# Move the second-stage operand sums (S1 to S4 and their low halves) from the Vector engine to GpSimd

A Trainium2 kernel in raw Bass, reviewed for correctness before it was run.

## The reference

~~~python
import jax, jax.numpy as jnp
from jax import lax
import numpy as np
D_MODEL = 1024
BATCH = 1
SEQ = 2048
DEPTH = 1
DEC_BATCH = 8
DEC_SEQ = 8
PAST_LEN = 16384
PAGE_SIZE = 128
MIX_WIDTH = D_MODEL
CONV_WIDTH = MIX_WIDTH // 2
CONV_GROUPS = 8
CONV_K = 3
M_WIDTH = MIX_WIDTH - CONV_WIDTH
M_HEADS = 4
HEAD_DIM = M_WIDTH // M_HEADS
N_META = 16
CHUNK = 128
EPS = 1e-6
PROJ_SPLITS = [CONV_WIDTH, CONV_WIDTH, CONV_WIDTH, CONV_WIDTH,
               M_WIDTH, M_WIDTH, M_WIDTH, M_WIDTH, M_WIDTH,
               M_HEADS, M_HEADS]
PROJ_WIDTH = sum(PROJ_SPLITS)
kernel_name = 'hymba_conv_mlstm_decode_step'
def rmsnorm(x, g):
    xf = x.astype(jnp.float32)
    y = xf * lax.rsqrt(jnp.mean(xf * xf, axis=-1, keepdims=True) + EPS)
    return (y * g.astype(jnp.float32)).astype(x.dtype)
def short_conv(u, buf, w):
    T = u.shape[1]
    ucat = jnp.concatenate([buf.astype(u.dtype), u], axis=1)
    y = w[0] * ucat[:, 0:T]
    for j in range(1, CONV_K):
        y = y + w[j] * ucat[:, j:j + T]
    return y, ucat[:, -(CONV_K - 1):]
def mlstm_chunk(q, k, v, ig, lf, c_prev, n_prev, m_prev):
    L = q.shape[2]
    b = jnp.cumsum(lf, axis=-1)
    causal = jnp.tril(jnp.ones((L, L), dtype=bool))
    log_d = jnp.where(causal, b[..., :, None] - b[..., None, :] + ig[..., None, :], -jnp.inf)
    m_inter = b + m_prev[..., None]
    m_t = jnp.maximum(m_inter, jnp.max(log_d, axis=-1))
    d = jnp.exp(log_d - m_t[..., None])
    inter = jnp.exp(m_inter - m_t)
    s = jnp.einsum('bhjd,bhsd->bhjs', q, k) * d
    num = jnp.einsum('bhjs,bhsv->bhjv', s, v) + inter[..., None] * jnp.einsum('bhjd,bhdv->bhjv', q, c_prev)
    den = jnp.sum(s, axis=-1) + inter * jnp.einsum('bhjd,bhd->bhj', q, n_prev)
    h = num / jnp.maximum(jnp.abs(den), jnp.exp(-m_t))[..., None]
    m_new = m_t[..., -1]
    w_last = jnp.exp(log_d[..., -1, :] - m_new[..., None])
    decay = inter[..., -1]
    c_new = decay[..., None, None] * c_prev + jnp.einsum('bhs,bhsd,bhsv->bhdv', w_last, k, v)
    n_new = decay[..., None] * n_prev + jnp.einsum('bhs,bhsd->bhd', w_last, k)
    return h, (c_new, n_new, m_new)
def mlstm_seq(q, k, v, ig, lf, state):
    B, H, T, D = q.shape
    nf = T // CHUNK
    hs = []
    if nf > 0:
        def to_chunks(a):
            a = a[:, :, :nf * CHUNK]
            a = a.reshape(a.shape[:2] + (nf, CHUNK) + a.shape[3:])
            return jnp.moveaxis(a, 2, 0)
        def body(carry, xs):
            qc, kc, vc, ic, fc = xs
            h, new = mlstm_chunk(qc, kc, vc, ic, fc, *carry)
            return new, h
        state, hc = lax.scan(body, state, tuple(to_chunks(a) for a in (q, k, v, ig, lf)))
        hs.append(jnp.moveaxis(hc, 0, 2).reshape(B, H, nf * CHUNK, D))
    if T % CHUNK:
        s0 = nf * CHUNK
        h, state = mlstm_chunk(q[:, :, s0:], k[:, :, s0:], v[:, :, s0:], ig[:, :, s0:], lf[:, :, s0:], *state)
        hs.append(h)
    h = hs[0] if len(hs) == 1 else jnp.concatenate(hs, axis=2)
    return h, state
def mixer_layer(x, conv_buf, c0, n0, m0, lead, norm_gain, w_in, conv_w, b_igate, b_fgate, mh_norm_gain, w_out):
    B, T, _ = x.shape
    xn = rmsnorm(x, norm_gain)
    proj = jnp.einsum('btd,dp->btp', xn, w_in)
    gb, gc, hc, zc, q, k, v, o, zm, ig, fg = jnp.split(proj, np.cumsum(PROJ_SPLITS)[:-1].tolist(), axis=-1)
    yc, conv_new = short_conv(gc * hc, conv_buf, conv_w)
    y_conv = gb * yc * jax.nn.silu(zc)
    def heads(a):
        return a.astype(jnp.float32).reshape(B, T, M_HEADS, HEAD_DIM).transpose(0, 2, 1, 3)
    qh, kh, vh = heads(q), heads(k) * (HEAD_DIM ** -0.5), heads(v)
    igh = (ig + b_igate).astype(jnp.float32).transpose(0, 2, 1)
    lfh = jax.nn.log_sigmoid((fg + b_fgate).astype(jnp.float32)).transpose(0, 2, 1)
    state = (c0.astype(jnp.float32), n0.astype(jnp.float32), m0.astype(jnp.float32))
    if lead > 0:
        h_lead, state = mlstm_chunk(qh[:, :, :lead], kh[:, :, :lead], vh[:, :, :lead],
                                    igh[:, :, :lead], lfh[:, :, :lead], *state)
        h_rest, state = mlstm_seq(qh[:, :, lead:], kh[:, :, lead:], vh[:, :, lead:],
                                  igh[:, :, lead:], lfh[:, :, lead:], state)
        h = jnp.concatenate([h_lead, h_rest], axis=2)
    else:
        h, state = mlstm_seq(qh, kh, vh, igh, lfh, state)
    h = h * lax.rsqrt(jnp.mean(h * h, axis=-1, keepdims=True) + EPS)
    h = h.transpose(0, 2, 1, 3).reshape(B, T, M_WIDTH) * mh_norm_gain.astype(jnp.float32)
    y_m = (h.astype(x.dtype) * jax.nn.sigmoid(o)) * jax.nn.silu(zm)
    out = jnp.einsum('btw,wd->btd', jnp.concatenate([y_conv, y_m], axis=-1), w_out)
    c_new, n_new, m_new = state
    return x + out, (conv_new, c_new.astype(x.dtype), n_new.astype(x.dtype), m_new.astype(x.dtype))
def setup_inputs(seed: int = 0) -> dict:
    key = jax.random.key(seed)
    ks = jax.random.split(key, 16)
    f32 = jnp.float32
    return {
        'x_prompt': jax.random.normal(ks[0], (BATCH, SEQ, D_MODEL), f32),
        'x_sample': jax.random.normal(ks[1], (DEC_BATCH, DEC_SEQ, D_MODEL), f32),
        'state_conv': jax.random.normal(ks[2], (DEC_BATCH, CONV_K - 1, CONV_WIDTH), f32),
        'state_mlstm_c': 0.5 * jax.random.normal(ks[3], (DEC_BATCH, M_HEADS, HEAD_DIM, HEAD_DIM), f32),
        'state_mlstm_n': 0.5 * jax.random.normal(ks[4], (DEC_BATCH, M_HEADS, HEAD_DIM), f32),
        'state_mlstm_m': jax.random.normal(ks[5], (DEC_BATCH, M_HEADS), f32),
        'meta_tokens': jax.random.normal(ks[6], (N_META, D_MODEL), f32),
        'norm_gain': 1.0 + 0.05 * jax.random.normal(ks[7], (D_MODEL,), f32),
        'w_in': jax.random.normal(ks[8], (D_MODEL, PROJ_WIDTH), f32) * D_MODEL ** -0.5,
        'conv_w': jax.random.normal(ks[9], (CONV_K, CONV_WIDTH), f32) * CONV_K ** -0.5,
        'b_igate': 0.1 * jax.random.normal(ks[10], (M_HEADS,), f32),
        'b_fgate': jnp.linspace(3.0, 6.0, M_HEADS, dtype=f32) + 0.1 * jax.random.normal(ks[11], (M_HEADS,), f32),
        'mh_norm_gain': 1.0 + 0.05 * jax.random.normal(ks[12], (M_WIDTH,), f32),
        'w_out': jax.random.normal(ks[13], (MIX_WIDTH, D_MODEL), f32) * MIX_WIDTH ** -0.5,
        'final_norm_gain': 1.0 + 0.05 * jax.random.normal(ks[14], (D_MODEL,), f32),
    }
def reference(x_prompt, x_sample, state_conv, state_mlstm_c, state_mlstm_n, state_mlstm_m,
              meta_tokens, norm_gain, w_in, conv_w, b_igate, b_fgate, mh_norm_gain, w_out, final_norm_gain):
    weights = (norm_gain, w_in, conv_w, b_igate, b_fgate, mh_norm_gain, w_out)
    Bp = x_prompt.shape[0]
    meta = jnp.broadcast_to(meta_tokens.astype(x_prompt.dtype)[None], (Bp, N_META, D_MODEL))
    xp = jnp.concatenate([meta, x_prompt], axis=1)
    conv0 = jnp.zeros((Bp, CONV_K - 1, CONV_WIDTH), x_prompt.dtype)
    c0 = jnp.zeros((Bp, M_HEADS, HEAD_DIM, HEAD_DIM), jnp.float32)
    n0 = jnp.zeros((Bp, M_HEADS, HEAD_DIM), jnp.float32)
    m0 = jnp.zeros((Bp, M_HEADS), jnp.float32)
    xs = x_sample
    cs, ns, ms, bs = state_mlstm_c, state_mlstm_n, state_mlstm_m, state_conv
    for _ in range(DEPTH):
        xp, (conv0, c0, n0, m0) = mixer_layer(xp, conv0, c0, n0, m0, N_META, *weights)
        xs, (bs, cs, ns, ms) = mixer_layer(xs, bs, cs, ns, ms, 0, *weights)
    y_prompt = rmsnorm(xp[:, N_META:], final_norm_gain)
    y_sample = rmsnorm(xs, final_norm_gain)
    return (y_prompt, y_sample, conv0, c0, n0, m0, bs, cs, ns, ms)
_drawn_inputs = setup_inputs
def setup_inputs(seed=0):
    import zlib
    import numpy as np
    out = dict(_drawn_inputs(seed))
    spreads = {}
    factors = {'meta_tokens': 2.695, 'mh_norm_gain': 5.424}
    for name, (base, spread) in spreads.items():
        noise = np.random.default_rng([zlib.crc32(name.encode()), seed]).standard_normal(out[name].shape)
        drawn = base * np.exp(spread * noise) if base else spread * noise
        out[name] = __import__('jax').numpy.asarray(drawn.astype(out[name].dtype))
    for name, factor in factors.items():
        out[name] = (out[name] * factor).astype(out[name].dtype)
    return out
~~~

## The kernel before

This version passed the check below.

Parts that the change does not touch are left out, as marked.

~~~python
import concourse.bass as bass
from concourse import mybir
from contextlib import ExitStack
F32 = mybir.dt.float32
F16 = mybir.dt.float16
BF16 = mybir.dt.bfloat16
ALU = mybir.AluOpType
ACT = mybir.ActivationFunctionType
P = 128
D = 1024
KT = D // P
SEQ = 2048
META = 16
DB, DS = 8, 8
MIX = META + DB * DS
H = 4
CW = 512
NB, CH = 4, 4
BT = CH * P
NTOK = MIX + SEQ
EPS = 1e-6
NEG = -1.0e30
WS = 64.0
SK = float(P) ** -0.5
K, V, Q, GC, HC, GB, ZC, O, ZM = range(9)
NT = 9
TILE_COL = {GB: 0, GC: CW, HC: 2 * CW, ZC: 3 * CW, Q: 4 * CW, K: 5 * CW, V: 6 * CW, O: 7 * CW, ZM: 8 * CW}
IG_COL, FG_COL = 9 * CW, 9 * CW + H
GR = 32 + H
A_COL = 40
DV1 = P + 1
STATES_IN = DB * H + DB * 2 * H
STATES_OUT = STATES_IN + 3 * H
PARAMS = KT + 4 * H
STAGES = 3
XBUF = 3
SEGS = [(0, META)] + [(META + DS * i, DS) for i in range(DB)]
SAMPLE_ROUNDS = [(0, 3), (3, 6), (6, 8)]
UNITS = SEQ // (2 * P)
A11, A12, A22, S1, S2, S3, S4 = range(7)
YOPS = 7
B_T1, B_T2, B_T3, B_T4, B_21, B_22, B_11 = range(7)
SLAB_HIGH = {K: 0, V: 1, Q: 2, GC: 3, HC: 4, GB: 5, ZC: 6, O: 7}
SLAB_LOW = {t + 1: slab for t, slab in SLAB_HIGH.items() if t < O}
T0_PRO = 2 + 2 * CH
T1_PRO = 4
X_HALF = {HC: (3,), GB: (5,), ZC: (7,)}
X_END = {V: (0,), Q: (1,), GC: (2,), HC: (4,), GB: (6,)}
X_SQUARE = {K: 0, Q: 1, GC: 2, HC: 3}
SPLIT_AT_HALF = {Q: (4,), GC: (5,), HC: (6,), GB: (7,), ZC: (8,)}
DVE_TURN = 72
ACT_TURN = 37
def t0_uses(b, first):
    names = []
    for t in range(NT):
        names += [("mix", t)] if b == 0 else []
        names += {V: [] if first and b == 0 else ["hT"], Q: ["kT"]}.get(t, [])
        names += [("x", r) for r in X_HALF.get(t, ()) + X_END.get(t, ())] if first else []
    return names
def t1_uses(b, first):
    names = []
    for t in range(NT):
        names += {K: ["mix cols"] if b == 0 else [], Q: ["cols"]}.get(t, []) if first else []
        names += {Q: ["args"], GC: ["kv"], HC: ["score"], GB: ["num"], O: ["hT"]}.get(t, []) if b == 0 else []
        names += [("state", t - V)] if b == 1 and t in (V, Q, GC) else []
        names += {ZC: ["gates"], ZM: ["next cols"] if b == NB - 2 else []}.get(t, []) if first else []
# ... lines 67 to 80 left out
def tok0(b):
    return MIX + BT * b
def nth(g, b):
    return g * NB + b
class Order:
# ... lines 86 to 107 left out
def build(nc, x_prompt, x_sample, state_conv, state_c, state_n, state_m, meta, norm_gain, w_in, conv_w,
# ... lines 109 to 111 left out
    with ctx:
        ctx.enter_context(nc.allow_non_contiguous_dma(reason="small parameters and states"))
        def sb(name, shape, dt=F32):
            return ctx.enter_context(nc.sbuf_tensor(name, shape, dt))
        def sem(name):
            return ctx.enter_context(nc.semaphore(name))
# ... lines 118 to 123 left out
        y_ops = nc.dram_tensor("y_ops", (UNITS, H, P, YOPS * 2 * P), F16, kind="Internal").ap()
# ... lines 125 to 185 left out
        Z = [(xs[0][:, :], xs[1][:, :]), (xs[2][:, :], flat[1])]
# ... lines 187 to 192 left out
        bank = [ctx.enter_context(nc.psum_tensor(f"bank{i}", [P, BT], F32)) for i in range(8)]
        PB, T0, T1, A, S, N = bank[0:2], bank[2], bank[3], bank[4], bank[5], bank[6:8]
        T1_END = t1(H, 0, "args", False) - t1_uses(0, False).index("args")
        SMP = [T1, PB[0]]
        CHAINS = [(A, S, N[0]), (PB[0], PB[1], N[1])]
# ... lines 198 to 255 left out
        def slab_loads(slab):
            return 16 * (NT * H // STAGES) + 32 * (slab // STAGES + 1)
        def y_quarter(ap, m):
            return ap.rearrange("p (r m t) -> p r m t", r=2, m=2)[:, :, m, :]
        def products(n):
# ... lines 261 to 271 left out
        def load_states(queue, g):
            src = state_c[:, bass.ds(g, 1), :, :].rearrange("b h d v -> d (b h) v")
            queue.dma_start(cs[:, :, 0:P], src).then_inc(cs_in, 16)
        def load_rows(queue, done, at, *parts):
            for src in parts:
                queue.dma_start(prow[at:at + src.shape[0], :], src).then_inc(done, 16)
# ... lines 278 to 363 left out
        def _(pool):
# ... lines 365 to 377 left out
            def x_power(unit):
                n = MIX if unit == 0 else P
                pool.wait_ge(x_sq, unit + 1)
                pool.tensor_scalar(msx[0:n, unit:unit + 1], ssx[0:n, unit:unit + 1], 1.0 / D, EPS, ALU.mult, ALU.add).then_inc(x_ms, 1)
                pool.wait_ge(x_ms, unit + 1)
                pool.tensor_tensor(rsx[0:n, unit:unit + 1], msx[0:n, unit:unit + 1], halves[0:n, 0:1], ALU.pow).then_inc(x_rs, 1)
# ... lines 384 to 414 left out
            pool.affine_select(out=segind[:, :], in_=segind[:, :], compare_op=ALU.is_ge, fill=0.0, base=META + DS - 1,
                               pattern=[[DS, DB]], channel_multiplier=-1).then_inc(const2, 1)
            pool.wait_ge(const2, 1)
            def store_y(g, b, part):
                done, out = ((yc_low, y_out_c), (ym_low, y_out_m))[part]
                pool.wait_ge(done, nth(g, b) + 1)
                ops = y_ops[2 * b:2 * b + 2, bass.ds(g, 1), :, :].rearrange("r g p e -> p (r g) e")
                src = yst[:, part, :, :, :].rearrange("p (r m) s t -> p r (m s t)", r=2)
                if part:
                    pool.dma_start(ops[:, :, A12 * 2 * P:(A22 + 1) * 2 * P], src).then_inc(out, 16)
                else:
                    pool.dma_start(ops[:, :, 0:2 * P], src[:, :, 0:2 * P]).then_inc(out, 16)
            def store_sums(g, b):
                pool.wait_ge(y_sums_low, nth(g, b) + 1)
                dst = y_ops[2 * b:2 * b + 2, bass.ds(g, 1), :, S1 * 2 * P:].rearrange("r g p e -> p (r g) e")
                pool.dma_start(dst, ysumst[:, :, :, :, :].rearrange("p r o s t -> p r (o s t)")).then_inc(y_out_s, 16)
            def output_sums(slab):
                pool.wait_ge(w_in_s[slab % STAGES], slab_loads(slab))
                if slab > 1:
                    pool.wait_ge(wo_low, slab - 1)
                raw, sums = w_raw(slab), wtmp[slab % 2]
                b11, b12, b21, b22 = raw[:, 0, 0, :], raw[:, 0, 1, :], raw[:, 1, 0, :], raw[:, 1, 1, :]
                for op, x, y in ((B_T1, b12, b11), (B_T2, b22, sums[:, B_T1, :]), (B_T3, b22, b12), (B_T4, b21, sums[:, B_T2, :])):
                    pool.tensor_tensor(sums[:, op, :], x, y, ALU.subtract).then_inc(wo_sums, 1)
                    pool.wait_ge(wo_sums, 4 * slab + op + 1)
            def store_mixed(g, part):
                done, out = ((mx_yc_low, mx_out_c), (mx_ym_low, mx_out_m))[part]
                pool.wait_ge(done, g + 1)
                dst = y_mid[bass.ds(g + H * part, 1), :, :, 0:MIX].rearrange("k p s t -> p (k s) t")
                pool.dma_start(dst, ystm[:, part, :, :]).then_inc(out, 16)
            def pool_block(g, b, first, following=None):
                if first:
                    x_power(1 + CH * (b + 1))
                if following == "output weights":
                    output_sums(0)
                if not (first and b == 0):
                    store_y(g if b else g - 1, b - 1 if b else NB - 1, 1)
                if first:
                    for c in range(1, CH):
                        x_power(1 + CH * (b + 1) + c)
                if following == "output weights":
                    for slab in range(1, 5):
                        output_sums(slab)
                if not (first and b == 0):
                    store_sums(g if b else g - 1, b - 1 if b else NB - 1)
                if b == 0:
                    pool.wait_ge(mx_ms, g + 1)
                    pool.tensor_tensor(hm[:, 4:5], hm[:, 3:4], halves[0:MIX, 0:1], ALU.pow).then_inc(mx_rs, 1)
                    store_mixed(g, 0)
                if b == 1:
# ... lines 465 to 471 left out
                if following == "output weights":
                    output_sums(7)
                pool.wait_ge(h_ms, nth(g, b) + 1)
                pool.tensor_tensor(hrs[:, :], hms[:, :], halves[:, :], ALU.pow).then_inc(h_rs, 1)
                if b == 0:
                    store_mixed(g, 1)
                if b == NB - 1:
                    pool.wait_ge(s_free, nth(g, b) * 3 + 3)
                    pool.dma_start(c_p[0, bass.ds(g, 1), :, :].rearrange("h d v -> d (h v)"), cn[:, 0:P]).then_inc(cn_out, 16)
            for b in range(NB - 1):
                pool_block(0, b, True)
            with pool.Fori(1, H) as g:
                pool_block(g - 1, NB - 1, False)
                for b in range(NB - 1):
                    pool_block(g, b, False)
            pool_block(H - 1, NB - 1, False, "output weights")
            store_y(H - 1, NB - 1, 1)
            store_sums(H - 1, NB - 1)
            def residuals(n):
                pool.wait_ge(r_in[n % 2], 32 * (n // 2 + 1))
                pool.wait_ge(p1_copied, n + 1)
                z1, z2 = Z[n % 2]
                for part in (z1[:, BT:D], z2[:, BT:D], z2[:, 0:BT]):
                    pool.tensor_tensor(part, part, p1s[n % 2], ALU.add).then_inc(x_plus, 1)
            def b_power(tile, n):
                pool.wait_ge(b_ms, tile + 1)
                pool.tensor_tensor(rsx[0:n, tile:tile + 1], msx[0:n, tile:tile + 1], halves[0:n, 0:1], ALU.pow).then_inc(b_rs, 1)
            def store_unit(n):
                for m in (1, 0):
                    b_power(1 + 2 * n + 1 - m, P)
# ... lines 502 to 531 left out
        def _(pe):
# ... lines 533 to 770 left out
            for n in range(UNITS):
# ... lines 772 to 790 left out
                pe.wait_ge(c22_out, n + 1)
                product(n, three, S4, B_22, False)
                if n == 0:
                    pe.wait_ge(finals, 1)
# ... lines 795 to 797 left out
        def _(act):
# ... lines 799 to 845 left out
            def mixed_start(g, b, t, first):
                count = t0(g, b, ("mix", t), first)
                src = T0[:, 0:MIX]
                if t in (HC, GB):
                    return
                act.wait_ge(t0_full, count + 1)
# ... lines 852 to 864 left out
                    mark(fn(tzm[:, :], src, ACT.Tanh, scale=0.5 / WS).then_inc(mx_tanh_zc, 1), mx_tanh_zc, g + 1)
                if t == O:
                    mark(fn(tom[:, :], src, ACT.Tanh, scale=0.5 / WS).then_inc(t0_free, 1), t0_free, count + 1)
                if t == ZM:
                    mark(fn(tzm[:, :], src, ACT.Tanh, scale=0.5 / WS).then_inc(mx_tanh_zm, 1), mx_tanh_zm, g + 1)
            def heads_high(g, b, count):
                n = nth(g, b)
                act.wait_ge(t0_free, count + 1)
                act.wait_ge(y_out_m, (n - 1) * 16)
                mark(fn(yst[:, 1, :, 0, :], chunks(dp[:, :]), ACT.Copy).then_inc(ym_high, 1), ym_high, n)
            def sums_high(g, b):
                n = nth(g, b)
                act.wait_ge(y_sums, n)
                act.wait_ge(y_out_s, (n - 1) * 16)
                mark(fn(ysumst[:, :, :, 0, :].rearrange("p r o t -> p (r o) t"), ysum[:, :, :, :].rearrange("p r o t -> p (r o) t"),
                        ACT.Copy).then_inc(y_sums_high, 1), y_sums_high, n)
            def at_half(g, b, t, first):
                if first and b == 0:
                    for tile in SPLIT_AT_HALF.get(t, ()):
                        split_w(0, tile)
                if t == V and not (first and b == 0):
                    heads_high(g, b, t0(g, b, "hT", first))
                if t == GC and not (first and b == 0):
                    sums_high(g, b)
                if t == GC and b == 0:
# ... lines 890 to 901 left out
            def evacuate(g, b, t):
                n = nth(g, b)
                i, left = evacuations(g, b, t)
                src, free = PB[i][:, :], p_free[i]
                if t in (HC, GB):
                    return
                act.wait_ge(tile_done, n * NT + (t + 1))
# ... lines 909 to 918 left out
                if t == ZC:
                    act.wait_ge(g_done, n)
                    mark(fn(tz[:, :], src, ACT.Tanh, scale=0.5 / WS).then_inc(tanh_zc, 1), tanh_zc, n + 1)
                if t == O:
                    mark(fn(to[:, :], src, ACT.Tanh, scale=0.5 / WS).then_inc(free, 1), free, left + 1)
                if t == ZM:
                    act.wait_ge(yc_ready, n + 1)
                    mark(fn(tz[:, :], src, ACT.Tanh, scale=0.5 / WS).then_inc(tanh_zm, 1), tanh_zm, n + 1)
            def at_end(g, b, t, first):
                n = nth(g, b)
                if t == Q:
                    act.wait_ge(ym_low, n)
                    act.wait_ge(sel_ready, n + 1)
                    for out, src, kind, full, free, value in ((dp, A, 3, a_full, a_free, n * 3 + 1),
                                                              (eh, N[0], 4, e_full, e_ready, n + 1)):
                        act.wait_ge(full, value)
                        for c in range(CH):
                            cc = slice(c * P, (c + 1) * P)
                            last = fn(out[:, cc], src[:, cc], ACT.Exp, bias=sel[:, c, kind:kind + 1])
                            if c < CH - 1:
                                did(last)
                        mark(last.then_inc(free, 1), free, value)
                if t == GB and b == 0:
                    act.wait_ge(mx_rec, g + 1)
                    mark(fn(junk[0:MIX, 0:P], T1[0:MIX, 0:P], ACT.Square, scale=hm[:, 1:2], accum_out=hm[:, 2:3]).then_inc(mx_sq, 1), mx_sq, g + 1)
                if t == ZC:
                    act.wait_ge(yc_ready, n + 1)
                    act.wait_ge(y_out_c, n * 16)
                    mark(fn(yst[:, 0, :, 0, :], chunks(yc[:, :]), ACT.Copy).then_inc(yc_high, 1), yc_high, n + 1)
                    if b == 0:
                        act.wait_ge(mx_yc, g + 1)
# ... lines 950 to 985 left out
            def act_block(g, b, first, following):
# ... lines 987 to 992 left out
                for t in range(NT):
                    if b == 0:
                        mixed_start(g, b, t, first)
                    at_half(g, b, t, first)
                    if t in (HC, GB):
                        x_end(b, t, first)
                    evacuate(g, b, t)
                    if t not in (HC, GB):
                        x_end(b, t, first)
                    at_end(g, b, t, first)
                    if following == "weights":
                        act.wait_ge(tile_done, nth(g, b) * NT + (t + 1))
                        split_w(g + 1, t)
                        if t < NT - 2:
                            act.wait_ge(w_low, (g + 1) * NT + t)
                            load_w(act, g + 1, t + 2)
                    if following == "output weights":
                        if t in (K, HC):
                            act.wait_ge(tile_done, nth(g, b) * NT + (K if t == K else V) + 1)
                        if t in SLAB_HIGH:
                            output_high(SLAB_HIGH[t])
# ... lines 1014 to 1080 left out
        def _(dve):
# ... lines 1082 to 1092 left out
            def x_low_part(i):
# ... lines 1094 to 1096 left out
                mark(tt(xTl[:, 4 * r:4 * r + 4, tok:tok + n], xtmp[i % 2][:, 0:4 * n].rearrange("p (k t) -> p k t", k=4),
                   xTh[:, 4 * r:4 * r + 4, tok:tok + n], ALU.subtract).then_inc(x_low, 1), x_low, i + 1)
            def x_gain(unit, r, count0):
                n, i = (MIX if unit == 0 else P), 2 * unit + r
# ... lines 1101 to 1103 left out
            def gate_abs(unit, n):
                dve.wait_ge(g_logits, unit + 1)
                count = GATE_COUNTS[unit]
                mark(stt(grow[:, 0:n], T1[64:64 + GR, 0:n], 1.0 / WS, grow[:, 0:n], ALU.mult, ALU.add).then_inc(t1_free, 1), t1_free, count + 1)
                f, t = grow[0:H, 0:n], gt[:, 0:n]
                mark(stt(t, f, -1.0, f, ALU.mult, ALU.min).then_inc(g_abs, 1), g_abs, unit + 1)
# ... lines 1110 to 1126 left out
            def gate_turn(unit, tok, n):
# ... lines 1128 to 1130 left out
                if unit == 0:
                    did(copy(t, a))
                    did(tt(samples(t)[:, :, 0], samples(t)[:, :, 0], sm0[:, :], ALU.max))
                    did(scan(mrow[:, META:MIX], forget[:, :], t[:, META:MIX], 0.0, ALU.add, ALU.max))
                else:
                    dve.wait_ge(t1_free, COLS_COUNTS[unit - 1] + 1)
                if unit:
                    k = CH
                    before = mst[:, 1 + CH * (unit - 1):1 + CH * unit]
                    did(copy(arow[:, :], a))
                    did(tt(chunks(trr[32:GR, :]), chunks(a), wide(ends, P), ALU.subtract))
                    did(tt(drl[:, k * H:2 * k * H].rearrange("p (c h) -> p c h", h=H), wide(before, H), each_head(k), ALU.mult))
                else:
                    k, before = DB, sm0[:, :]
                    did(ts(rows[96:96 + H, 0:META], mrow[:, 0:META], -1.0, None, ALU.mult))
                    did(tt(samples(rows[96:96 + H, :]), wide(before, DS), samples(mrow), ALU.subtract))
                    did(ts(trr[32:GR, 0:META], a[:, 0:META], mrow[:, META - 1:META], None, ALU.subtract))
                    did(tt(samples(trr[32:GR, :]), samples(a), wide(ends, DS), ALU.subtract))
                    did(copy(rows[64:64 + H, :], mrow[:, 0:n]))
                did(stt(trr[0:H, 0:n], bcum[:, 0:n], -1.0, mrow[:, 0:n], ALU.mult, ALU.subtract))
                did(tt(rl[:, 0:k], before, ends, ALU.subtract))
                if unit == 0:
                    did(tt(smn[:, :], samples(bcum)[:, :, DS - 1], ends, ALU.add))
                mark(tt(drl[:, 0:k * H].rearrange("p (c h) -> p c h", h=H), wide(rl[:, 0:k], H), each_head(k), ALU.mult)
                     .then_inc(rows_ready, 1), rows_ready, unit + 1)
            def gate_parts(tok):
                block_of, rest = slice(tok, tok + BT), lf[:, :]
                did(copy(mparts[0:H, block_of], mrow[:, :]))
                did(tt(rest, mrow[:, :], mparts[0:H, block_of], ALU.subtract))
                did(copy(mpart[:, :], rest))
                did(copy(mparts[32:GR, block_of], mpart[:, :]))
                did(tt(mparts[64:64 + H, block_of], rest, mpart[:, :], ALU.subtract))
            def each_head(segments):
                return selh[0:H, :].unsqueeze(1).broadcast_to([H, segments, H])
            def split_w(g, t):
                dve.wait_ge(w_high, g * NT + (t + 1))
                mark(stt(Wl[:, t, :, :], wst[t % STAGES][:, :, :], WS, Wh[:, t, :, :], ALU.mult, ALU.subtract).then_inc(w_low, 1), w_low, g * NT + (t + 1))
            def mixed_conv(g):
                conv(ycm[:, 0:META], g, lambda j: um[:, j:j + META])
                conv(samples(ycm), g, lambda j: useg[:, :, j:j + DS])
                did(copy(u[:, 0:2], um[:, META:META + 2]))
            def conv(out, g, tap):
                did(ts(out, tap(0), cwt[:, bass.ds(g, 1), 0], None, ALU.mult))
                for j in (1, 2):
                    did(stt(out, tap(j), cwt[:, bass.ds(g, 1), j], out, ALU.mult, ALU.add))
            def mixed_start(g, b, t, first):
                at = t0(g, b, ("mix", t), first)
                src = T0[:, 0:MIX]
                if t == GC:
                    tt_ = pick(cs[:, :, P], nst[:, :, bass.ds(g, 1)].rearrange("p b o -> p (b o)"))
                    mark(tt_.then_inc(mx_n, 1), mx_n, g + 1)
                if t == HC:
                    dve.wait_ge(t0_full, at + 1)
                    dve.wait_ge(t0_free, t0(g, b, ("mix", GC), first) + 1)
# ... lines 1185 to 1193 left out
                if t == ZC:
                    dve.wait_ge(mx_tanh_zc, g + 1)
                    mark(stt(zsm[:, :], tzm[:, :], 1.0, src, ALU.add, ALU.mult).then_inc(t0_free, 1), t0_free, at + 1)
                    dve.wait_ge(t0_free, at + 1)
                    mark(stt(ycm[:, :], ycm[:, :], 0.5 / WS, zsm[:, :], ALU.mult, ALU.mult).then_inc(mx_yc, 1), mx_yc, g + 1)
                if t == ZM:
                    dve.wait_ge(t0_free, t0(g, b, ("mix", O), first) + 1)
                    did(ts(tom[:, :], tom[:, :], 1.0, mhg[:, bass.ds(g, 1)], ALU.add, ALU.mult))
                    dve.wait_ge(mx_tanh_zm, g + 1)
                    mark(stt(zsm[:, :], tzm[:, :], 1.0, src, ALU.add, ALU.mult).then_inc(t0_free, 1), t0_free, at + 1)
                    dve.wait_ge(t0_free, at + 1)
                    mark(stt(Gm[:, :], tom[:, :], 0.25 / WS, zsm[:, :], ALU.mult, ALU.mult).then_inc(mx_g, 1), mx_g, g + 1)
                    dve.wait_ge(mx_g, g + 1)
                    dve.wait_ge(t1_full, t1(g, b, "hT", first) + 1)
                    mark(tt(ymm[:, :], T1[:, 0:MIX], Gm[:, :], ALU.mult).then_inc(t1_free, 1), t1_free, t1(g, b, "hT", first) + 1)
            def heads_out(g, b, at):
                n = nth(g, b)
                dve.wait_ge(t0_full, at + 1)
                dve.wait_ge(g_done, n)
                mark(tt(dp[:, :], T0[:, :], G[:, :], ALU.mult).then_inc(t0_free, 1), t0_free, at + 1)
                dve.wait_ge(ym_high, n)
                for op, x, y in ((S1, y_quarter(yc[:, :], 1), y_quarter(dp[:, :], 1)),
                                 (S2, ysum[:, :, 0, :], y_quarter(yc[:, :], 0)),
                                 (S3, y_quarter(yc[:, :], 0), y_quarter(yc[:, :], 1)),
                                 (S4, y_quarter(dp[:, :], 0), ysum[:, :, 1, :])):
                    last = tt(ysum[:, :, op - S1, :], x, y, ALU.add if op == S1 else ALU.subtract)
                    if op < S4:
                        did(last)
                mark(last.then_inc(y_sums, 1), y_sums, n)
                dve.wait_ge(ym_high, n)
                mark(tt(yst[:, 1, :, 1, :], chunks(dp[:, :]), yst[:, 1, :, 0, :], ALU.subtract).then_inc(ym_low, 1), ym_low, n)
            def sums_low(g, b):
                n = nth(g, b)
                dve.wait_ge(y_sums_high, n)
                mark(tt(ysumst[:, :, :, 1, :].rearrange("p r o t -> p (r o) t"), ysum[:, :, :, :].rearrange("p r o t -> p (r o) t"),
                        ysumst[:, :, :, 0, :].rearrange("p r o t -> p (r o) t"), ALU.subtract).then_inc(y_sums_low, 1), y_sums_low, n)
            def update(g, b, c):
                n = nth(g, b)
                kv, full, free = ((A, a_full, a_free), (S, s_full, s_free))[c % 2]
                dve.wait_ge(full, n * 3 + (2 + c // 2))
                mark(stt(cn[:, :], cn[:, :], sel[:, c, 2:3], kv[:, 0:DV1], ALU.mult, ALU.add).then_inc(free, 1), free, n * 3 + (2 + c // 2))
            def at_half(g, b, t, first):
                n = nth(g, b)
                if first and b == 0:
                    for tile in SPLIT_AT_HALF.get(t, ()):
                        split_w(0, tile)
                if t == V and not (first and b == 0):
                    heads_out(g, b, t0(g, b, "hT", first))
                if t == Q:
# ... lines 1243 to 1259 left out
                        gate_scan(b + 2, tok0(b + 1), BT)
                        if b == NB - 2:
                            gate_turn(b + 2, tok0(b + 1), BT)
                if first:
                    for r in X_HALF.get(t, ()):
                        x_gain(1 + CH * (b + 1) + r // 2, r % 2, t0(g, b, ("x", r), first))
                        x_low_part(2 * (1 + CH * (b + 1)) + r)
            def evacuate(g, b, t):
                n = nth(g, b)
                i, left = evacuations(g, b, t)
                src, free = PB[i][:, :], p_free[i]
                if t == HC:
                    if b:
                        did(copy(u[:, 0:2], u[:, BT:BT + 2]))
                    dve.wait_ge(tile_done, n * NT + (t + 1))
                    j, before = evacuations(g, b, GC)
                    dve.wait_ge(p_free[j], before + 1)
                    mark(stt(u[:, 2:], src, 1 / WS, gcs[:, :], ALU.mult, ALU.mult).then_inc(free, 1), free, left + 1)
                    dve.wait_ge(free, left + 1)
                    mark(ts(yc[:, :], u[:, 0:BT], cwt[:, bass.ds(g, 1), 0], None, ALU.mult).then_inc(gc_used, 1), gc_used, n + 1)
                    dve.wait_ge(gc_used, n + 1)
                    did(stt(yc[:, :], u[:, 1:1 + BT], cwt[:, bass.ds(g, 1), 1], yc[:, :], ALU.mult, ALU.add))
                    did(stt(yc[:, :], u[:, 2:2 + BT], cwt[:, bass.ds(g, 1), 2], yc[:, :], ALU.mult, ALU.add))
                    if b == NB - 1:
                        did(pick(cpo[:, bass.ds(g, 1), :].rearrange("p o j -> p (o j)"), u[:, BT:BT + 2]))
                if t == GB:
                    dve.wait_ge(tile_done, n * NT + (t + 1))
                    mark(stt(yc[:, :], src, 1 / WS, yc[:, :], ALU.mult, ALU.mult).then_inc(free, 1), free, left + 1)
                if t == ZC:
                    j, before = evacuations(g, b, GB)
                    dve.wait_ge(p_free[j], before + 1)
                    dve.wait_ge(tanh_zc, n + 1)
                    mark(stt(zs[:, :], tz[:, :], 1.0, src, ALU.add, ALU.mult).then_inc(free, 1), free, left + 1)
                    dve.wait_ge(free, left + 1)
                    mark(stt(yc[:, :], yc[:, :], 0.5 / WS, zs[:, :], ALU.mult, ALU.mult).then_inc(yc_ready, 1), yc_ready, n + 1)
                if t == ZM:
                    j, before = evacuations(g, b, O)
                    dve.wait_ge(p_free[j], before + 1)
                    did(ts(to[:, :], to[:, :], 1.0, mhg[:, bass.ds(g, 1)], ALU.add, ALU.mult))
                    dve.wait_ge(tanh_zm, n + 1)
                    mark(stt(zs[:, :], tz[:, :], 1.0, src, ALU.add, ALU.mult).then_inc(free, 1), free, left + 1)
                    dve.wait_ge(free, left + 1)
                    mark(stt(G[:, :], to[:, :], 0.25 / WS, zs[:, :], ALU.mult, ALU.mult).then_inc(g_done, 1), g_done, n + 1)
            def select(g, b, first):
                n = nth(g, b)
                if first and b == 0:
                    dve.wait_ge(const2, 1)
# ... lines 1307 to 1321 left out
                did(ts(rbm[64:64 + H, :], rows[96:96 + H, :], selh[96:96 + H, one], None, ALU.mult))
            def at_end(g, b, t, first):
                n = nth(g, b)
                if t == K and not first:
                    select(g, b, first)
                if t == Q:
                    dve.wait_ge(e_ready, n + 1)
                    mark(tt(eh[:, :], eh[:, :], qf[:, :], ALU.mult).then_inc(q_scaled, 1), q_scaled, n + 1)
                if t == GC:
                    dve.wait_ge(s_full, n * 3 + 1)
                    dve.wait_ge(a_free, n * 3 + 1)
                    mark(tt(dp[:, :], dp[:, :], S[:, :], ALU.mult).then_inc(s_free, 1), s_free, n * 3 + 1)
                if t == HC and not (first and b == 0):
                    sums_low(g, b)
                if t == ZC:
                    dve.wait_ge(a_free, n * 3 + 2)
                    update(g, b, 1)
                    dve.wait_ge(yc_high, n + 1)
                    mark(tt(yst[:, 0, :, 1, :], chunks(yc[:, :]), yst[:, 0, :, 0, :], ALU.subtract).then_inc(yc_low, 1), yc_low, n + 1)
                if t == O:
                    dve.wait_ge(a_free, n * 3 + 3)
                    update(g, b, 3)
                    if b == NB - 1:
                        dve.wait_ge(s_free, n * 3 + 3)
                        did(pick(npo[:, bass.ds(g, 1)], cn[:, P:DV1]))
                    dve.wait_ge(n_full, n + 1)
# ... lines 1348 to 1353 left out
                    dve.wait_ge(h_sq, n + 1)
                    mark(ts(hms[:, :], hss[:, :], 1.0 / P, EPS, ALU.mult, ALU.add).then_inc(h_ms, 1), h_ms, n + 1)
                    dve.wait_ge(h_rs, n + 1)
                    did(tt(hf[:, :], rec[:, :], hrs[:, :], ALU.mult))
# ... lines 1358 to 1364 left out
                if b == 1 and t in (V, Q, GC):
# ... lines 1366 to 1368 left out
                    for i in range(i0, i1):
                        ins = stt(cs[:, i, :], cs[:, i, :], dselm[:, i:i + 1], T1[:, (i - i0) * DV1:(i - i0 + 1) * DV1], ALU.mult, ALU.add)
                        if i == i1 - 1:
                            mark(ins.then_inc(t1_free, 1), t1_free, at + 1)
# ... lines 1373 to 1386 left out
            def mixed_end(g, b, t, first):
                if t == GC:
                    at = t1(g, b, "kv", first)
                    dve.wait_ge(t1_full, at + 1)
                    mark(ts(kwm[:, :], T1[0:MIX, 0:P], selm[:, 1:2], None, ALU.mult).then_inc(t1_free, 1), t1_free, at + 1)
                if t == HC:
                    at = t1(g, b, "score", first)
                    dve.wait_ge(t1_full, at + 1)
# ... lines 1395 to 1399 left out
                if t == GB:
# ... lines 1401 to 1408 left out
                    dve.wait_ge(mx_sq, g + 1)
                    mark(ts(hm[:, 3:4], hm[:, 2:3], 1.0 / P, EPS, ALU.mult, ALU.add).then_inc(mx_ms, 1), mx_ms, g + 1)
                    dve.wait_ge(mx_rs, g + 1)
                    did(tt(hm[:, 5:6], hm[:, 1:2], hm[:, 4:5], ALU.mult))
                    mark(ts(hnm[:, :], T1[0:MIX, 0:P], hm[:, 5:6], None, ALU.mult).then_inc(t1_free, 1), t1_free, at + 1)
                if t == ZC:
                    dve.wait_ge(mx_yc_high, g + 1)
                    mark(tt(ystm[:, 0, 1, :], ycm[:, :], ystm[:, 0, 0, :], ALU.subtract).then_inc(mx_yc_low, 1), mx_yc_low, g + 1)
                if t == ZM:
                    dve.wait_ge(mx_ym_high, g + 1)
                    mark(tt(ystm[:, 1, 1, :], ymm[:, :], ystm[:, 1, 0, :], ALU.subtract).then_inc(mx_ym_low, 1), mx_ym_low, g + 1)
            def output_low(slab):
                i, q = slab // 2, slab % 2
# ... lines 1422 to 1426 left out
                did(stt(low[0], wtmp[slab % 2][:, 0:3, :], WS, high[0], ALU.mult, ALU.subtract))
                mark(stt(low[1][:, 0, :], wtmp[slab % 2][:, 3, :], WS, high[1][:, 0, :], ALU.mult, ALU.subtract).then_inc(wo_low, 1), wo_low, slab + 1)
            def dve_block(g, b, first, following):
                for t in range(NT):
# ... lines 1431 to 1433 left out
                    if first:
                        for r in X_END.get(t, ()):
                            x_gain(1 + CH * (b + 1) + r // 2, r % 2, t0(g, b, ("x", r), first))
                        if b == 0 and t == V:
                            split_w(0, STAGES)
                    if b == 0 and t == HC:
                        mixed_conv(g)
                    evacuate(g, b, t)
# ... lines 1442 to 1452 left out
            GATE_COUNTS = [1, 3] + [t1(0, b, "gates", True) for b in range(NB - 1)]
            COLS_COUNTS = ([t1(0, 0, "mix cols", True)] + [t1(0, b, "cols", True) for b in range(NB - 1)] +
# ... lines 1455 to 1464 left out
            dve.wait_ge(g_high, 1)
            did(stt(Wg[:, :, 64:64 + H], wgst[:, :, H:2 * H], WS, Wg[:, :, 0:H], ALU.mult, ALU.subtract))
            mark(stt(Wg[:, :, 96:96 + H], wgst[:, :, 0:H], WS, Wg[:, :, 32:GR], ALU.mult, ALU.subtract).then_inc(g_low, 1), g_low, 1)
            x_gain(1, 0, 2)
            x_gain(1, 1, 3)
# ... lines 1470 to 1503 left out
            gate_turn(1, MIX, BT)
            for b in range(NB - 1):
                dve_block(0, b, True, None)
            with dve.Fori(1, H) as g:
                order.enter(g)
                dve_block(g - 1, NB - 1, False, "weights")
                for b in range(NB - 1):
                    dve_block(g, b, False, None)
            order.leave(H - 1)
            dve_block(H - 1, NB - 1, False, "output weights")
            n_last = NB * H
            heads_out(H, 0, t0(H, 0, "hT", False) - t0_uses(0, False).index("hT"))
            sums_low(H, 0)
            mark(memset(den[:, 0:1], 0.0).then_inc(finals, 1), finals, 1)
            def b_mean(tile, n):
                dve.wait_ge(b_sq, tile + 1)
                mark(ts(msx[0:n, tile:tile + 1], ssx[0:n, tile:tile + 1], 1.0 / D, EPS, ALU.mult, ALU.add).then_inc(b_ms, 1), b_ms, tile + 1)
            def b_final(tile, z, n):
                dve.wait_ge(b_rs, tile + 1)
                mark(stt(z, z, rsx[0:n, tile:tile + 1], fgain[0:n, :], ALU.mult, ALU.mult).then_inc(b_out, 1), b_out, tile + 1)
            def add_bank(z, bank_, done, value):
                mark(stt(z, bank_, 1 / WS, z, ALU.mult, ALU.add).then_inc(done, 1), done, value)
            n = DB * DS
            dve.wait_ge(smp_r_in, 16)
            for h in range(2):
# ... lines 1529 to 1571 left out
_INS = ['x_prompt', 'x_sample', 'state_conv', 'state_mlstm_c', 'state_mlstm_n', 'state_mlstm_m', 'meta_tokens',
        'norm_gain', 'w_in', 'conv_w', 'b_igate', 'b_fgate', 'mh_norm_gain', 'w_out', 'final_norm_gain']
_OUTS = [(1, SEQ, D), (DB, DS, D), (1, 2, CW), (1, H, P, P), (1, H, P), (1, H),
         (DB, 2, CW), (DB, H, P, P), (DB, H, P), (DB, H)]
def kernel(**inputs):
# ... lines 1577 to 1582 left out
    for name in _INS:
        a = _np.ascontiguousarray(inputs[name])
        arrays[f"in_{name}"] = a
        args.append(nc.dram_tensor(f"in_{name}", a.shape, _mybir.dt.from_np(a.dtype), kind="ExternalInput").ap())
    for i, shape in enumerate(_OUTS):
        args.append(nc.dram_tensor(f"out_{i}", shape, _mybir.dt.float32, kind="ExternalOutput").ap())
    args.append(nc.dram_tensor("y_mid", (KT, P, 2, NTOK), _mybir.dt.float16, kind="Internal").ap())
# ... lines 1590 to 1593 left out
~~~

## The change

The Vector engine carries the heaviest load in each block, so the four operand sums that feed the output product, and the fp16 low part of those sums, are handed to GpSimd. GpSimd forms the sums right after it stores the previous block's head outputs, and forms the low part just before it stores the sums. The `y_sums` semaphore now counts four per block. The engines that reuse `dp`, `yc` and `zs` wait for GpSimd to finish reading, and the Vector engine's own operation count per loop turn is lowered to match.

~~~diff
--- before.py
+++ after.py
@@ -47,9 +47,9 @@
 X_HALF = {HC: (3,), GB: (5,), ZC: (7,)}
 X_END = {V: (0,), Q: (1,), GC: (2,), HC: (4,), GB: (6,)}
 X_SQUARE = {K: 0, Q: 1, GC: 2, HC: 3}
 SPLIT_AT_HALF = {Q: (4,), GC: (5,), HC: (6,), GB: (7,), ZC: (8,)}
-DVE_TURN = 72
+DVE_TURN = 60
 ACT_TURN = 37
 def t0_uses(b, first):
     names = []
     for t in range(NT):
@@ -423,9 +423,21 @@
                 if part:
                     pool.dma_start(ops[:, :, A12 * 2 * P:(A22 + 1) * 2 * P], src).then_inc(out, 16)
                 else:
                     pool.dma_start(ops[:, :, 0:2 * P], src[:, :, 0:2 * P]).then_inc(out, 16)
+            def y_operands(g, b):
+                n = nth(g, b)
+                for i, (op, x, y) in enumerate(((S1, y_quarter(yc[:, :], 1), y_quarter(dp[:, :], 1)),
+                                                (S2, ysum[:, :, 0, :], y_quarter(yc[:, :], 0)),
+                                                (S3, y_quarter(yc[:, :], 0), y_quarter(yc[:, :], 1)),
+                                                (S4, y_quarter(dp[:, :], 0), ysum[:, :, 1, :]))):
+                    pool.tensor_tensor(ysum[:, :, op - S1, :], x, y, ALU.add if op == S1 else ALU.subtract).then_inc(y_sums, 1)
+                    pool.wait_ge(y_sums, n * 4 + (i + 1))
             def store_sums(g, b):
+                pool.wait_ge(y_sums_high, nth(g, b) + 1)
+                parts = ysumst[:, :, :, :, :].rearrange("p r o s t -> p (r o) s t")
+                pool.tensor_tensor(parts[:, :, 1, :], ysum[:, :, :, :].rearrange("p r o t -> p (r o) t"), parts[:, :, 0, :],
+                                   ALU.subtract).then_inc(y_sums_low, 1)
                 pool.wait_ge(y_sums_low, nth(g, b) + 1)
                 dst = y_ops[2 * b:2 * b + 2, bass.ds(g, 1), :, S1 * 2 * P:].rearrange("r g p e -> p (r g) e")
                 pool.dma_start(dst, ysumst[:, :, :, :, :].rearrange("p r o s t -> p r (o s t)")).then_inc(y_out_s, 16)
             def output_sums(slab):
@@ -448,8 +460,9 @@
                 if following == "output weights":
                     output_sums(0)
                 if not (first and b == 0):
                     store_y(g if b else g - 1, b - 1 if b else NB - 1, 1)
+                    y_operands(g if b else g - 1, b - 1 if b else NB - 1)
                 if first:
                     for c in range(1, CH):
                         x_power(1 + CH * (b + 1) + c)
                 if following == "output weights":
@@ -485,8 +498,9 @@
                 for b in range(NB - 1):
                     pool_block(g, b, False)
             pool_block(H - 1, NB - 1, False, "output weights")
             store_y(H - 1, NB - 1, 1)
+            y_operands(H - 1, NB - 1)
             store_sums(H - 1, NB - 1)
             def residuals(n):
                 pool.wait_ge(r_in[n % 2], 32 * (n // 2 + 1))
                 pool.wait_ge(p1_copied, n + 1)
@@ -873,9 +887,9 @@
                 act.wait_ge(y_out_m, (n - 1) * 16)
                 mark(fn(yst[:, 1, :, 0, :], chunks(dp[:, :]), ACT.Copy).then_inc(ym_high, 1), ym_high, n)
             def sums_high(g, b):
                 n = nth(g, b)
-                act.wait_ge(y_sums, n)
+                act.wait_ge(y_sums, 4 * n)
                 act.wait_ge(y_out_s, (n - 1) * 16)
                 mark(fn(ysumst[:, :, :, 0, :].rearrange("p r o t -> p (r o) t"), ysum[:, :, :, :].rearrange("p r o t -> p (r o) t"),
                         ACT.Copy).then_inc(y_sums_high, 1), y_sums_high, n)
             def at_half(g, b, t, first):
@@ -927,8 +941,9 @@
             def at_end(g, b, t, first):
                 n = nth(g, b)
                 if t == Q:
                     act.wait_ge(ym_low, n)
+                    act.wait_ge(y_sums, 4 * n)
                     act.wait_ge(sel_ready, n + 1)
                     for out, src, kind, full, free, value in ((dp, A, 3, a_full, a_free, n * 3 + 1),
                                                               (eh, N[0], 4, e_full, e_ready, n + 1)):
                         act.wait_ge(full, value)
@@ -1211,23 +1226,10 @@
                 dve.wait_ge(t0_full, at + 1)
                 dve.wait_ge(g_done, n)
                 mark(tt(dp[:, :], T0[:, :], G[:, :], ALU.mult).then_inc(t0_free, 1), t0_free, at + 1)
                 dve.wait_ge(ym_high, n)
-                for op, x, y in ((S1, y_quarter(yc[:, :], 1), y_quarter(dp[:, :], 1)),
-                                 (S2, ysum[:, :, 0, :], y_quarter(yc[:, :], 0)),
-                                 (S3, y_quarter(yc[:, :], 0), y_quarter(yc[:, :], 1)),
-                                 (S4, y_quarter(dp[:, :], 0), ysum[:, :, 1, :])):
-                    last = tt(ysum[:, :, op - S1, :], x, y, ALU.add if op == S1 else ALU.subtract)
-                    if op < S4:
-                        did(last)
-                mark(last.then_inc(y_sums, 1), y_sums, n)
                 dve.wait_ge(ym_high, n)
                 mark(tt(yst[:, 1, :, 1, :], chunks(dp[:, :]), yst[:, 1, :, 0, :], ALU.subtract).then_inc(ym_low, 1), ym_low, n)
-            def sums_low(g, b):
-                n = nth(g, b)
-                dve.wait_ge(y_sums_high, n)
-                mark(tt(ysumst[:, :, :, 1, :].rearrange("p r o t -> p (r o) t"), ysum[:, :, :, :].rearrange("p r o t -> p (r o) t"),
-                        ysumst[:, :, :, 0, :].rearrange("p r o t -> p (r o) t"), ALU.subtract).then_inc(y_sums_low, 1), y_sums_low, n)
             def update(g, b, c):
                 n = nth(g, b)
                 kv, full, free = ((A, a_full, a_free), (S, s_full, s_free))[c % 2]
                 dve.wait_ge(full, n * 3 + (2 + c // 2))
@@ -1268,8 +1270,9 @@
                 n = nth(g, b)
                 i, left = evacuations(g, b, t)
                 src, free = PB[i][:, :], p_free[i]
                 if t == HC:
+                    dve.wait_ge(y_sums, 4 * n)
                     if b:
                         did(copy(u[:, 0:2], u[:, BT:BT + 2]))
                     dve.wait_ge(tile_done, n * NT + (t + 1))
                     j, before = evacuations(g, b, GC)
@@ -1288,8 +1291,9 @@
                 if t == ZC:
                     j, before = evacuations(g, b, GB)
                     dve.wait_ge(p_free[j], before + 1)
                     dve.wait_ge(tanh_zc, n + 1)
+                    dve.wait_ge(y_sums_low, n)
                     mark(stt(zs[:, :], tz[:, :], 1.0, src, ALU.add, ALU.mult).then_inc(free, 1), free, left + 1)
                     dve.wait_ge(free, left + 1)
                     mark(stt(yc[:, :], yc[:, :], 0.5 / WS, zs[:, :], ALU.mult, ALU.mult).then_inc(yc_ready, 1), yc_ready, n + 1)
                 if t == ZM:
@@ -1330,10 +1334,8 @@
                 if t == GC:
                     dve.wait_ge(s_full, n * 3 + 1)
                     dve.wait_ge(a_free, n * 3 + 1)
                     mark(tt(dp[:, :], dp[:, :], S[:, :], ALU.mult).then_inc(s_free, 1), s_free, n * 3 + 1)
-                if t == HC and not (first and b == 0):
-                    sums_low(g, b)
                 if t == ZC:
                     dve.wait_ge(a_free, n * 3 + 2)
                     update(g, b, 1)
                     dve.wait_ge(yc_high, n + 1)
@@ -1512,9 +1514,8 @@
             order.leave(H - 1)
             dve_block(H - 1, NB - 1, False, "output weights")
             n_last = NB * H
             heads_out(H, 0, t0(H, 0, "hT", False) - t0_uses(0, False).index("hT"))
-            sums_low(H, 0)
             mark(memset(den[:, 0:1], 0.0).then_inc(finals, 1), finals, 1)
             def b_mean(tile, n):
                 dve.wait_ge(b_sq, tile + 1)
                 mark(ts(msx[0:n, tile:tile + 1], ssx[0:n, tile:tile + 1], 1.0 / D, EPS, ALU.mult, ALU.add).then_inc(b_ms, 1), b_ms, tile + 1)
~~~

## The check

The check is the build for the chip, then a run in the instruction-level simulator with its race detector on. The run must end, and the outputs must be finite and agree with the reference within bounds. The ways it can end:

A. it passes
B. a data race: two accesses to the same memory (SBUF, PSUM or DRAM) that nothing orders, a PSUM bank conflict among them
C. a semaphore race: a wait that different increments can meet, or an increment or clear that is not ordered with a wait and can change what the wait sees
D. deadlock or hang: instructions wait on each other for ever, whether the build finds the cycle, the simulator stops, or the run times out
E. NaN or inf turns up in an output or on the way
F. wrong values: finite, but they differ from the reference by more than the check allows
G. a read of memory that was never written or still holds another tile's data, or an access out of bounds
H. the build refuses the kernel: no space, an operand or instruction that the hardware rules do not allow, or a check of the builder such as low-precision accumulation
I. the chip stops the program with an error

## The review, before the run

Notation: n is `nth(g, b)` of the running block. The sums handled in it belong to block n-1.

**Counts on `y_sums`.** `y_operands` issues four operations, each with `.then_inc(y_sums, 1)`, and waits `n * 4 + (i + 1)` using the previous block's index. After the first call the count is 4, after the k-th it is 4k, and after the call behind the loop it is 64. Inside block n the readers wait for `4 * n`. The first block skips the call and waits for 0. GpSimd is the only incrementer.

**Counts on `y_sums_high` and `y_sums_low`.** ScalarE raises the first to n. GpSimd waits `nth(prev) + 1`, which is also n, and then raises the second to n. The Vector wait at ZC asks for n. All agree.

**`DVE_TURN`.** `heads_out` loses three `did` calls (S1 to S3). It runs in four blocks per turn, so 72 - 12 = 60. The other removed operations used `mark`.

**`dp`.** The Vector engine writes it in `heads_out`. GpSimd reads it after `store_y` has waited for `ym_low`, which follows that write. The next writer is the ScalarE Exp at Q, now behind `act.wait_ge(y_sums, 4 * n)`. Safe.

**`yc`.** It is finished at ZC of block n-1. The next write is at HC, behind the new `dve.wait_ge(y_sums, 4 * n)`. Safe.

**`ysum`.** ScalarE and GpSimd reads of the previous contents finish before `store_sums` ends, so the next `y_operands` cannot overrun them. The ZC wait before the `zs` write suggests shared storage. GpSimd starts writing only after `ym_low`, hence after `g_done` n and the last read of `zs`. ScalarE's later `to` and `tz` writes at O and ZM follow `yc_ready`, so they also sit behind the ZC wait.

**`ysumst`.** The low half is written after `y_sums_high`, which ScalarE raises only after `y_out_s` reached `(n - 1) * 16`. The outgoing DMA waits for `y_sums_low`. Safe.

**GpSimd after GpSimd.** The Trainium skill's GPSIMD Engine Reference says program order does not synchronise the cores. Every dependent pair here has a semaphore wait, including S2 after S1 and S4 after S2.

**Deadlock.** GpSimd reaches `y_operands` after `x_power` of the first unit, whose square ScalarE does at K, and after `ym_low`, made at V. The new waits sit at Q and HC.
- Early blocks: `store_sums` follows the remaining `x_power` calls, the last fed by ScalarE at HC. The Vector engine needs it only at ZC.
- Last block: `output_sums(0)` already precedes `store_y`. `output_sums(4)` needs `wo_low` 3, which the Vector engine gives at GC (`SLAB_LOW`), also before ZC. ScalarE runs `heads_high` at V's half, before `output_high(1)`.
- Block 0: the `mx_ms` exchange at GB comes after `store_sums`, whose inputs exist by GC.

No cycle found.

**Shapes and dtypes.** Views are [P, 2, 128] and [P, 8, 128]. Operands are all in SBUF, and the fp32 minus fp16 into fp16 form is the one the Vector engine used. Subtract order is kept. Arithmetic is unchanged.

**Least trusted place.** This is the tail after the loop. `sums_low(H, 0)` used to hold the Vector engine until `y_sums_high`. Now `finals` can fire while GpSimd still reads `yc`, `dp` and `ysum`. This matters only if a later Vector write or a load gated by `finals` shares their storage. The visible Vector writes there go to `den`, `msx` and the residual buffers (`xs`, `flat[1]`). ScalarE still waits for `y_sums` 64 through `sums_high`. A second, smaller doubt is `zsm`, written in `mixed_start` just before the ZC wait; it appears to be its own tile. The hidden allocations keep both from being closed completely.

`4 * n` puts the integer on the left of a runtime value, where visible lines put it on the right. That is a small build risk.

Chances: A 72%, B 13%, C 3%, D 4%, E 1%, F 2%, G 1%, H 3%, I 1%.

Forecast: A.

## The result

The version passed the check. It also gave the right result on a Trainium2 chip.

## An earlier try

An earlier version of this change deadlocked:

~~~text
DeadlockException: Deadlock detected!
simulate(): machine quiescent with 13 timeline(s) still parked — deadlock:
  core 0 I-1902: parked on SemWait { wait: SyncWait { sync_type: semaphore, id: 123, ant_name: Some("x_scaled"), wait_mode: sem_ge_imm, wait_value: Some(11), wait_reg: None }, receive_overhead_ns: 12 }
  core 0 I-384: parked on SemWait { wait: SyncWait { sync_type: semaphore, id: 120, ant_name: Some("x_sq"), wait_mode: sem_ge_imm, wait_value: Some(12), wait_reg: None }, receive_overhead_ns: 35 }
  core 0 I-386: parked on DeviceAcquire { device: Engine { engine: Pool, component: WAIT_STAGE }, role: OTHER, parts: DeviceParts { mask: 65535, mode: 0 } }
  core 0 I-388: parked on DeviceAcquire { device: Engine { engine: Pool, component: WAIT_STAGE }, role: OTHER, parts: DeviceParts { mask: 65535, mode: 0 } }
  core 0 I-390: parked on DeviceAcquire { device: Engine { engine: Pool, component: WAIT_STAGE }, role: OTHER, parts: DeviceParts { mask: 65535, mode: 0 } }
  core 0 I-391: parked on DeviceAcquire { device: Engine { engine: Pool, component: WAIT_STAGE }, role: OTHER, parts: DeviceParts { mask: 65535, mode: 0 } }
[cut]
~~~

From that version to this one:

~~~diff
--- before.py
+++ after.py
@@ -455,23 +455,22 @@
                 dst = y_mid[bass.ds(g + H * part, 1), :, :, 0:MIX].rearrange("k p s t -> p (k s) t")
                 pool.dma_start(dst, ystm[:, part, :, :]).then_inc(out, 16)
             def pool_block(g, b, first, following=None):
                 if first:
                     x_power(1 + CH * (b + 1))
                 if following == "output weights":
                     output_sums(0)
                 if not (first and b == 0):
                     store_y(g if b else g - 1, b - 1 if b else NB - 1, 1)
+                    y_operands(g if b else g - 1, b - 1 if b else NB - 1)
                 if first:
                     for c in range(1, CH):
                         x_power(1 + CH * (b + 1) + c)
-                if not (first and b == 0):
-                    y_operands(g if b else g - 1, b - 1 if b else NB - 1)
                 if following == "output weights":
                     for slab in range(1, 5):
                         output_sums(slab)
                 if not (first and b == 0):
                     store_sums(g if b else g - 1, b - 1 if b else NB - 1)
                 if b == 0:
                     pool.wait_ge(mx_ms, g + 1)
                     pool.tensor_tensor(hm[:, 4:5], hm[:, 3:4], halves[0:MIX, 0:1], ALU.pow).then_inc(mx_rs, 1)
                     store_mixed(g, 0)
~~~

## Which parts matter

Each of these was run through the same check:

- the change without its part at lines 489 to 877 (from `store_sums(H - 1, NB - 1)`) of the kernel before: gave wrong values ("output 0 (1, 2048, 1024): relative error 5.577e-01 (under 2e-2 is asked for); farthest at (0, 1841, 826): -3.7764976024627686 for 4.088080883026123 / output 1 (8, 8, 1024): relative error 1.135e-06 (under 2e-2 is asked for); farthest at (6, 3, 328): -1.2490381002426147 for -1.2490307092666626 / output 2 (1, 2, 512): relative error 5.224e-07 (under 2e-2 is asked for); farthest at (0, 1, 122): -3.7871172428131104 for -3.7871129512786865")
- the change without its part at lines 931 to 1229 (from `act.wait_ge(sel_ready, n + 1)`) of the kernel before: was refused by the build ("AssertionError: (SemaphoreHandle(name='dve_step', num=185), 72, 60) /   line 1603, in kernel: build(nc, *args) /   line 1094, in build: @block.vector")

## Why

**Placement of `y_operands`, decided by the earlier try.** In code order, ScalarE's `act.wait_ge(y_sums, 4 * n)` stands at the end of tile Q. By `X_SQUARE = {K: 0, Q: 1, GC: 2, HC: 3}`, the squares for c = 2 and c = 3 belong to later tiles, GC and HC.

In the earlier version GpSimd ran `x_power` for c = 1 to 3 before `y_operands`. The log shows a wait on `x_sq` for 12. `x_power` waits for `unit + 1`, so the unit is 11 = 1 + CH * (1 + 1) + 2, which is b = 1, c = 2. That is the first block that calls `y_operands`.

GpSimd therefore waited for a square that ScalarE does at GC, while ScalarE stood at Q waiting for `y_sums` to reach 4. ScalarE's own park is not in the printed part of the log; it follows from the code.

In this version `y_operands` sits right after `store_y`. Ahead of it in that block stand only c = 0, whose square belongs to K, and the wait for `ym_low`, which is made at V; the last block also has `output_sums(0)` there. Both come before the waits at Q (ScalarE) and HC (Vector engine).

**Counts.** Each call adds 4, so the sums handled in block n end at 4n. `wait_ge(y_sums, n * 4 + (i + 1))`, with the previous block's n, runs through the four values up to that count.

**The tail call, decided by a run.** One run left out both `y_operands(H - 1, NB - 1)` and the `4 * n` in `sums_high`. Output 0 was wrong by 5.577e-01; the other printed outputs were right.

Inside the blocks, ScalarE's wait at the end of Q still stood before `sums_high` at GC, so the old `n` there did no harm. After the loop n is 16 and the count was already 60, so ScalarE went on, and `ysum` held something other than the last block's sums. The worst row, 1841, lies in the fourth 512-token block, as this explains. Keeping the call but leaving `sums_high` at `n` would let ScalarE read too early in the tail: not run.

**`DVE_TURN`, decided by a run.** `heads_out` loses three `did` calls in each of four blocks, so 72 - 12 = 60. With the old `heads_out` kept, the build refused with `(SemaphoreHandle(name='dve_step', num=185), 72, 60)`. That run stopped at the build, so it says nothing about the Q wait that was left out with it.

**Buffers now shared across engines.**
- `dp`: GpSimd reads it in `y_operands`; ScalarE overwrites it by Exp after the wait at Q.
- `yc`: the Vector engine overwrites it at HC after `dve.wait_ge(y_sums, 4 * n)`.
- `ysumst`: its low half is written after `y_sums_high`, which ScalarE raises only after `act.wait_ge(y_out_s, (n - 1) * 16)`, so the previous DMA has finished.
- `zs`: the Vector engine writes it after `dve.wait_ge(y_sums_low, n)`.

Dropping the waits at Q, HC or ZC one at a time was not run. By the code, dropping the wait at Q would let ScalarE's Exp overtake GpSimd's reads of `dp`. The wait at HC looks redundant while the one at Q stands: at Q the Vector engine waits for `e_ready` to reach `n + 1`, and ScalarE raises that after its own wait on `y_sums`.

**Not settled.** The allocations are left out, so whether shared storage makes the ZC wait necessary is not visible. The same holds for buffers written after `finals`, which no longer waits for the low sums. That the tail is safe rests on the pass. Nothing shown measures whether the change made the kernel faster.

## On a chip

The version also gave the right result on a Trainium2 chip, but one good run does not cover every timing between the engines. The Trainium skill's "GPSIMD Engine Reference" says that consecutive GpSimd instructions are not a barrier between its cores; the code puts a semaphore wait between each dependent pair here, S2 after S1 and S4 after S2 included.

## The review in hindsight

The forecast of A was right. The deciding step was in the deadlock paragraph: "GpSimd reaches `y_operands` after `x_power` of the first unit, whose square ScalarE does at K, and after `ym_low`, made at V. The new waits sit at Q and HC." This is the property that the earlier try lacked, and that try deadlocked.

Two other points were confirmed by runs. With the old `heads_out` kept, the build's assertion printed 72 against 60, which is the difference of 12 that the review counted. The final count of 64 needs the call behind the loop, and output 0 was wrong in the run that left out that call together with the `4 * n` in `sums_high`.

The review named the tail after the loop as least trusted, because `finals` no longer waits for `y_sums_high`. With the allocations left out this could not be closed by reading, and the 13% on a race reflected that fairly.

One check missed a useful fact. The new wait at Q already orders ScalarE before `sums_high` in every block, so the `4 * n` there matters only in the tail. The order of `at_end` for Q and `at_half` for GC in `act_block` shows it.

The build risk given to `4 * n` did not come true.

## What to carry to other kernels

When work moves to another engine, list what that engine must wait for before it signals, and check that none of it is made later in program order by an engine that waits for the signal. Moving the same call past a few unrelated steps was enough to deadlock here. When work lags one block behind its loop, check that the last block gets its call after the loop, because a count already reached lets the reader go on with wrong data. Recount any declared number of steps when operations leave an engine.
